# A change to a kernel

A Trainium2 kernel in Tile. Each change is traced through the code before it is run; then its result is given, and at the end why.

## The inputs

From the reference program:

~~~python
D_MODEL = 1024
BATCH = 1
SEQ = 1024
DEPTH = 1
POOL_WINDOWS = (2, 4, 8, 16)
POOL_GROUPS = len(POOL_WINDOWS)
POOL_GROUP_DIM = D_MODEL // 8
POOL_WIDTH = POOL_GROUPS * POOL_GROUP_DIM
DN_HEAD_DIM = 128
DN_HEADS = D_MODEL // 128
DN_WIDTH = DN_HEADS * DN_HEAD_DIM
CONV_WIDTH = 4
CHUNK = 64
FFN_HIDDEN = ((8 * D_MODEL // 3) + 127) // 128 * 128
N_SUBLAYERS = 3
RMS_EPS = 1e-6
L2_EPS = 1e-6
MIX_IN_SIZES = (POOL_WIDTH, DN_WIDTH, DN_WIDTH, DN_WIDTH, DN_WIDTH, DN_HEADS, DN_HEADS, D_MODEL, D_MODEL)
MIX_IN_WIDTH = int(sum(MIX_IN_SIZES))
MIX_IN_SPLITS = tuple(int(s) for s in np.cumsum(MIX_IN_SIZES)[:-1])
kernel_name = "hybrid_pool_deltanet_macaron_adaln"
_drawn_inputs = setup_inputs
def setup_inputs(seed: int = 0) -> dict:
    key = jax.random.key(seed)
    ks = jax.random.split(key, 20)
    D, L, F = D_MODEL, DEPTH, FFN_HIDDEN
    def nrm(k, shape, fan_in):
        return jax.random.normal(k, shape, jnp.float32) * fan_in ** -0.5
    x = jax.random.normal(ks[0], (BATCH, SEQ, D), jnp.float32)
    c = jax.random.normal(ks[1], (BATCH, D), jnp.float32)
    ada_w = 0.5 * nrm(ks[2], (L, D, N_SUBLAYERS * 3 * D), D)
    ada_b = 0.01 * jax.random.normal(ks[3], (L, N_SUBLAYERS * 3 * D), jnp.float32)
    norm_g = 1.0 + 0.05 * jax.random.normal(ks[4], (L, N_SUBLAYERS, D), jnp.float32)
    ffn1_w_in = nrm(ks[5], (L, D, 2 * F), D)
    ffn1_w_out = nrm(ks[6], (L, F, D), F)
    ffn2_w_in = nrm(ks[7], (L, D, 2 * F), D)
    ffn2_w_out = nrm(ks[8], (L, F, D), F)
    mix_w_in = nrm(ks[9], (L, D, MIX_IN_WIDTH), D)
    conv_w = nrm(ks[10], (L, CONV_WIDTH, 3 * DN_WIDTH), CONV_WIDTH)
    a_log = jnp.log(jax.random.uniform(ks[11], (L, DN_HEADS), jnp.float32, minval=1.0, maxval=16.0))
    dt = jnp.exp(jax.random.uniform(ks[12], (L, DN_HEADS), jnp.float32,
                                    minval=math.log(1e-3), maxval=math.log(1e-1)))
    dt_bias = dt + jnp.log(-jnp.expm1(-dt))
    dn_norm_g = 1.0 + 0.05 * jax.random.normal(ks[13], (L, DN_HEAD_DIM), jnp.float32)
    pool_w = nrm(ks[14], (L, POOL_GROUPS, POOL_GROUP_DIM, POOL_GROUP_DIM), POOL_GROUP_DIM)
    pool_scale = 1.0 + 0.1 * jax.random.normal(ks[15], (L, POOL_WIDTH), jnp.float32)
    pool_proj = nrm(ks[16], (L, POOL_WIDTH, D), POOL_WIDTH)
    dn_proj = nrm(ks[17], (L, DN_WIDTH, D), DN_WIDTH)
    mix_w_out = nrm(ks[18], (L, D, D), D)
    final_g = 1.0 + 0.05 * jax.random.normal(ks[19], (D,), jnp.float32)
    return {"x": x, "c": c, "ada_w": ada_w, "ada_b": ada_b, "norm_g": norm_g,
            "ffn1_w_in": ffn1_w_in, "ffn1_w_out": ffn1_w_out,
            "ffn2_w_in": ffn2_w_in, "ffn2_w_out": ffn2_w_out,
            "mix_w_in": mix_w_in, "conv_w": conv_w, "a_log": a_log, "dt_bias": dt_bias,
            "dn_norm_g": dn_norm_g, "pool_w": pool_w, "pool_scale": pool_scale,
            "pool_proj": pool_proj, "dn_proj": dn_proj, "mix_w_out": mix_w_out,
            "final_g": final_g}
def setup_inputs(seed=0):
    import zlib
    import numpy as np
    out = dict(_drawn_inputs(seed))
    spreads = {}
    factors = {'ada_b': 6.341, 'norm_g': 3.496, 'dn_norm_g': 8.0, 'pool_scale': 3.628}
    for name, (base, spread) in spreads.items():
        noise = np.random.default_rng([zlib.crc32(name.encode()), seed]).standard_normal(out[name].shape)
        drawn = base * np.exp(spread * noise) if base else spread * noise
        out[name] = __import__('jax').numpy.asarray(drawn.astype(out[name].dtype))
    for name, factor in factors.items():
        out[name] = (out[name] * factor).astype(out[name].dtype)
    return out
~~~

## The kernel

This version passes the check below. Parts that the changes do not touch are left out, as marked.

~~~python
from contextlib import ExitStack
from itertools import chain, cycle, islice
import numpy as np
import concourse.bass as bass
import concourse.tile as tile
from concourse import mybir
F32 = mybir.dt.float32
F32R = mybir.dt.float32r
F16 = mybir.dt.float16
AF = mybir.ActivationFunctionType
ALU = mybir.AluOpType
AX = mybir.AxisListType
P = 128
T = 1024
D = 1024
KD = D // P
HALF = 512
NH = T // HALF
NC = HALF // P
HEADS = 8
F = 2816
FT = F // P
EPS = 1e-6
NEG = -1.0e30
ESC = 256.0
C_ID, C_ONES, C_TRI, C_STRICT, C_CAUSAL, C_LEVEL = 0, 1, 2, 3, 4, 5
C_BASE = 2
RING = 1024
N_CONST = C_LEVEL + 4
V_ADAB, V_NG, V_FG, V_CONV, V_PS, V_DNG = 0, 72, 96, 104, 200, 204
V_ALOG, V_DTB, V_C, N_VEC = 205, 213, 221, 229
WEIGHT_AHEAD = 600
# ... lines 33 to 45 stand in the diff
        self.pools = pools
    def tile(self, shape, dt, **kw):
        n = (2 if dt == F16 else 4) * int(np.prod(shape[1:]))
        return self.pools[0 if n % 2048 == 0 else 1 if n % 512 == 0 else 2].tile(shape, dt, **kw)
def block(tc, ctx, xT, vec, cst, invw, ada_w, f1_in, f1_out, f2_in, f2_out, mix_in, mix_ba,
          pool_w, pool_proj, dn_proj, mix_out, outT):
    nc = tc.nc
    V, S, G, PE = nc.vector, nc.scalar, nc.gpsimd, nc.tensor
    cpool = ctx.enter_context(tc.tile_pool(name="const", bufs=1))
    xpool = ctx.enter_context(tc.tile_pool(name="x", bufs=1))
    rpad = ctx.enter_context(tc.tile_pool(name="rpad", bufs=1, side="right"))
    hpool = ctx.enter_context(tc.tile_pool(name="h", bufs=12))
    wpool = ctx.enter_context(tc.tile_pool(name="w", bufs=3))
    psum = ctx.enter_context(tc.tile_pool(name="psum", bufs=2, space=bass.MemoryType.PSUM))
    dram = ctx.enter_context(tc.tile_pool(name="dram", bufs=1, space=bass.MemoryType.DRAM))
    def bank(tag, shape=(P, HALF), dt=F32):
        return psum.tile(list(shape), dt, tag=tag, name=f"ps_{tag}",
                         bufs=1 if tag in ("scan", "oo") else 2)
    ct = cpool.tile([P, C_BASE, P], F32, name="ct")
    vt = cpool.tile([P, N_VEC], F32, name="vt")
    nc.sync.dma_start(vt, vec)
    ident, ones = ct[:, C_ID, :], ct[:, C_ONES, :]
    mhalf = cpool.tile([P, 8], F32, name="mhalf")
    mod = cpool.tile([P, 9, KD], F32, name="mod")
# ... lines 70 to 76 stand in the diff
    def phase_pool(name, side=None):
        return tc.tile_pool(name=name, bufs=1, side=side, reuse_waits="tile")
    class Ring:
        def __init__(self):
            self.slots, self.i = [], 0
        def set(self, *pools):
            self.slots, self.i = [(p, n) for p, n in pools for _ in range(n)], 0
        def __call__(self, shape, *tags):
            pool, n = self.slots[self.i % len(self.slots)]
            self.i += 1
            ts = [pool.tile([P, HALF], dt, tag=tag, name=tag, bufs=n)[:, :shape]
                  for tag, dt in tags]
            return ts if len(ts) > 1 else ts[0]
    wring, aring = Ring(), Ring()
    wring.set((wpool, 3))
    def act():
        return aring(HALF, ("act", F32))
# ... lines 94 to 100 stand in the diff
    def load(src, t=None):
        t = raw_tile(src.shape[-1]) if t is None else t
        nc.sync.dma_start(t, src)
        return t
    def weight(src, n, ahead=0):
        out = []
        with tc.high_priority(offset=ahead):
            for c in range(0, n, HALF):
                hi, lo = pair(min(n, HALF))
                split(load(src[:, c:c + min(n, HALF)]), hi, lo)
                out.append((hi, lo))
        return out
    def tiles(w, n, xs):
        return [(tuple(p[:, k % 4 * P:(k % 4 + 1) * P] for p in w[k // 4]), xs[k]) for k in range(n)]
    def mm3(ps, terms):
        for _ in mm3_steps(ps, terms):
            pass
    def mm3_steps(ps, terms):
        n, last = 0, 3 * len(terms) - 1
        for (wh, wl), (xh, xl) in terms:
            for a, b in ((wh, xh), (wh, xl), (wl, xh)):
                PE.matmul(ps, lhsT=a, rhs=b, start=n == 0, stop=n == last)
                n += 1
            yield
    def power(out, in_):
        G.tensor_tensor(out=out, in0=in_, in1=mhalf[:, :in_.shape[-1]], op=ALU.pow)
    def row_bcast(ps, cols):
        for c in range(NC):
# ... lines 129 to 135 stand in the diff
            if n < len(parts) * KD:
                (i, c), k = parts[n // KD], n % KD
                w = load(ada_w[i, :, k, c * HALF:(c + 1) * HALF])
# ... lines 139 to 145 stand in the diff
        if pool:
            S.mul(w if k else acc, w, f)
            if k:
                G.tensor_tensor(out=acc, in0=acc, in1=w, op=ALU.add)
        elif k == 0:
# ... lines 151 to 158 stand in the diff
        b = V_ADAB + i * KD + c * NC
        mc = mod[:, i, c * NC:(c + 1) * NC]
        V.tensor_tensor(out=mc, in0=ps[:, :NC], in1=vt[:, b:b + NC], op=ALU.add)
        if i % 3 == 2 and i != 5:
            V.tensor_scalar(out=mc, in0=mc, scalar1=0.5, scalar2=None, op0=ALU.mult)
    def ada_coef(s, ms=slice(0, KD)):
        V.scalar_tensor_tensor(out=coef[:, s, ms], in0=mod[:, 3 * s + 1, ms], scalar=1.0,
                               in1=vt[:, V_NG + s * KD:V_NG + (s + 1) * KD][:, ms],
                               op0=ALU.add, op1=ALU.mult)
    def squares(x, hf, sqs=None, engs=(G, V)):
        accs = [act() for _ in range(2)]
        def add(eng, a, b):
            eng.tensor_tensor(out=a, in0=a, in1=b, op=ALU.add)
        for k in range(KD):
            if k < 2:
                S.activation(accs[k], x[k][hf], AF.Square)
# ... lines 175 to 177 left out
            add(engs[k % 2], accs[k % 2], sq)
            if k == (KD - 2 if engs[0] is engs[1] else KD - 1):
                add(engs[1], accs[1], accs[0])
        return accs[1]
    def rstd_rows(acc, tag="scan", tag0="oo"):
        ps = bank(tag0)
        for c in range(NC):
            PE.matmul(ps[:, c:c + 1], lhsT=acc[:, c * P:(c + 1) * P], rhs=ones[:, 0:1],
                      start=True, stop=True)
        r = cpool.tile([P, NC], F32, tag="rstd", name="rstd", bufs=2)
        V.tensor_scalar(out=r, in0=ps[:, :NC], scalar1=1.0 / D, scalar2=EPS,
                        op0=ALU.mult, op1=ALU.add)
        power(r, r)
        rb = bank(tag, (P, NC, P))
        row_bcast(rb, r)
        return rb.rearrange("p c t -> p (c t)")
    def h_pair(hf, k):
        tag, n = ("hx", 4) if hf == 1 and k < 4 else ("h", 12)
        return tuple(hpool.tile([P, HALF], F32R, tag=tag + e, name=tag + e, bufs=n) for e in "hl")
    def norm_steps(x, s, hf, keep=False, rb=None, pool_lo=0):
        rb = rb or rstd_rows(squares(x, hf))
        for k in range(KD):
# ... lines 200 to 202 left out
            shift = mod[:, 3 * s, k:k + 1]
            hi, lo = h_pair(hf, k)
            if pool_lo and k % pool_lo == 0:
                S.activation(t, t, AF.Identity, bias=shift)
                split(t, hi, lo, G)
            else:
                S.activation(hi, t, AF.Identity, bias=shift)
                V.scalar_tensor_tensor(out=lo, in0=t, scalar=shift, in1=hi.bitcast(F32),
# ... lines 211 to 213 left out
            yield hi, lo
    def normed(h, s, hf, keep, tags=("scan", "oo")):
        total = squares(x, hf)
        if hf == 0:
            h.append([])
            steps = norm_steps(x, s, hf, keep, rstd_rows(total, *tags), 1)
            return (h[0].append(p) for p in steps)
        def rest(*tags):
            h[1] = list(norm_steps(x, s, hf, keep, rstd_rows(total, *tags)))
        h.append(rest)
    def accumulate(x, gs, ws, gate, hf, mh, steps):
        for m in range(NC):
            k = mh * NC + m
            ps = bank(PSUM_OUT[m])
            mm3(ps, [(tuple(p[:, m * P:(m + 1) * P] for p in w), g) for w, g in zip(ws, gs)])
# ... lines 229 to 235 stand in the diff
            g = {}
            def middles(pairs):
                w = {}
                for i, hf in pairs:
                    if i not in w:
                        w[i] = ins(i)
                    g[i, hf] = middle(i, hf, w[i])
            def out(hfs, steps=iter(())):
                for mh in range(NH):
                    ws = [outs(i, mh) for i in js]
                    for hf in hfs:
# ... lines 247 to 276 stand in the diff
        sums = {}
        def swiglu(pg, pu):
            t = act()
            S.activation(t, pg, AF.Silu)
            V.tensor_tensor(out=t, in0=t, in1=pu, op=ALU.mult)
            return gated(fpool, t)
        def middle(f, hf, w):
            pg, pu = bank("pj"), bank("t")
            mm3(pg, tiles(w[0], KD, h[hf]))
            mm3(pu, tiles(w[1], KD, h[hf]))
            return swiglu(pg, pu)
        def sub(out, a, b, eng=V):
            eng.tensor_tensor(out=out, in0=a, in1=b, op=ALU.subtract)
        def f32(t):
            return t.bitcast(F32)
        def h_sums():
# ... lines 293 to 295 left out
            def keep_sum(n, src, p):
                split(src, *p)
                sums[n].append(p)
            def t_pair(n):
                return tuple(pool.tile([P, HALF], F32R, tag=f"t{n}{e}", name=f"t{n}{e}", bufs=4)
                             for e in "hl")
            def sum3(k):
                keep_sum("3", nt[:, k, :], t_pair("3"))
            for k in range(4):
# ... lines 305 to 307 left out
                sub(t, h12, f32(b11h), G)
                sub(t, t, f32(b11l), G)
                keep_sum("1", t, t_pair("1"))
                yield
                h22 = act()
                G.tensor_tensor(out=h22, in0=f32(b22h), in1=f32(b22l), op=ALU.add)
                sub(h12, h22, h12, G)
                sub(h22, h22, t)
                keep_sum("2", h22, t_pair("2"))
                yield
                if k < 2:
                    sum3(k)
                    yield
            def sum4(k):
                (t2h, t2l), (b21h, b21l) = sums["2"][k], h[0][k + 4]
                t = act()
                G.tensor_tensor(out=t, in0=f32(t2h), in1=f32(t2l), op=ALU.add)
                sub(t, t, f32(b21h))
                sub(t, t, f32(b21l))
                keep_sum("4", t, h_pair(1, k))
            for f, k in ((sum4, 0), (sum4, 1), (sum3, 2), (sum3, 3), (sum4, 2), (sum4, 3)):
                f(k)
                yield
        def lead(js, middles, g):
            if first:
                first(h, js, g, swiglu, middle)
                return islice(steps, N_OUT)
            middles([(js[0], 0)])
            h[1]()
            middles([(js[1], 0)])
            middles([(js[0], 1)])
            for _ in range(N_MID):
# ... lines 340 to 406 stand in the diff
    p_dram = dram.tile([4, NH, P, HALF], F32, name="p_dram")
    q_dram = dram.tile([4, NH, P, HALF], F32, name="q_dram")
    sg_dram = dram.tile([2, KD, NH, P, HALF], F32, name="sg_dram")
    with phase_pool("ffn1") as fpool:
        aring.set((fpool, N_ACT))
        start = ExitStack()
        spool = start.enter_context(phase_pool("start", "right"))
        for k in range(KD):
            nc.sync.dma_start(x[k][0], xT[:, k, :HALF])
        nc.sync.dma_start(ct, cst[:, :C_BASE, :])
        class First:
            def __init__(self):
                self.w = {j: [[], []] for j in range(2)}
            def load(self, c):
                for j in range(2):
                    for i in range(2):
                        p = tuple(spool.tile([P, HALF], F32R, tag=f"f{e}", name=f"f{e}", bufs=8)
                                  for e in "hl")
                        split(load(f1_in[j, :, i, c * HALF:(c + 1) * HALF]), *p)
                        self.w[j][i].append(p)
            def __call__(self, h, js, g, swiglu, middle):
# ... lines 428 to 434 stand in the diff
                        for k in range(4):
                            PE.matmul(ps[j][i], lhsT=w[a][:, k * P:(k + 1) * P],
                                      rhs=h[0][4 * c + k][e], start=c == k == n == 0,
                                      stop=c == 1 and k + n == 5)
                def scaled(k):
                    V.tensor_tensor(out=nt[:, k % 4, :], in0=x[k][0], in1=rb, op=ALU.mult)
                def modulated(k):
                    t, f, shift = nt[:, k % 4, :], coef[:, 0, k:k + 1], mod[:, 0, k:k + 1]
                    hi, lo = h_pair(0, k)
                    S.activation(hi, t, AF.Identity, bias=shift, scale=f)
                    V.tensor_scalar(out=t, in0=t, scalar1=f, scalar2=shift, op0=ALU.mult, op1=ALU.add)
                    V.tensor_tensor(out=lo, in0=t, in1=hi.bitcast(F32), op=ALU.subtract)
                    return hi, lo
                def slots():
                    pool, tag, n = next(free)
                    return pool.tile([P, HALF], F32, tag=tag, name="ada_raw", bufs=n)
                for c in range(NH):
                    self.load(c)
                    for k in range(KD):
                        for i in (1, 0):
                            w = load(ada_w[i, :, k, c * HALF:(c + 1) * HALF], slots())
                            if c == i == 0:
                                for m, p in enumerate(shift):
                                    PE.matmul(p[:, :1], lhsT=w[:, m * P:(m + 1) * P], rhs=sc[:, k:k + 1],
                                              start=k == 0, stop=k == KD - 1)
                            else:
                                ada_add(accs[2 * c + i], w, k, i == 0 and k < KD - 1)
# ... lines 462 to 466 left out
                    ada_sum(1, c, accs[2 * c + 1])
                    if c == 0:
                        for m, p in enumerate(shift):
                            V.tensor_tensor(out=mod[:, 0, m:m + 1], in0=p[:, :1],
                                            in1=vt[:, V_ADAB + m:V_ADAB + m + 1], op=ALU.add)
                        ps = [[bank("pj"), bank("t")] for _ in js]
                    else:
                        ada_sum(0, c, accs[2])
                    if c == 1:
                        terms(*last)
                    ada_coef(0, slice(c * NC, (c + 1) * NC))
                    h[0].extend([modulated(c * NC + k) for k in range(NC)])
                    for j in js:
                        for i in range(2):
                            last = c, j, i
                            if c == 1 or j + i < 2:
                                terms(*last)
                sq = [spool.tile([P, HALF], F32, name=f"sq{i}") for i in range(2)]
                rb = rstd_rows(squares(x, 1, sq, (V, V)), "inv")
                for j in js:
                    g[j, 0] = swiglu(*ps[j])
                h[1].extend(norm_steps(x, 0, 1, True, rb))
                gate = ada([2], accs)
                for j in js:
                    for _ in range(KD):
                        next(gate)
                    g[j, 1] = middle(j, 1, self.w[j])
                for _ in gate:
                    pass
                start.close()
        hn = []
# ... lines 498 to 508 stand in the diff
        mixer(tc, BySize(rows, parts, odds), locals())
    with phase_pool("ffn2") as fpool:
        aring.set((fpool, N_ACT))
        hn = []
        def reload(src, t, p):
            nc.sync.dma_start(t, src)
            split(t, *p)
            return p
        with phase_pool("mout") as mo:
            wring.set((wpool, 3), (mo, 4))
            pp = [[reload(p_dram[g, hf], x[g % 3][hf],
                          tuple(mo.tile([P, HALF], F32R, tag=e, name=e, bufs=8) for e in ("ph", "pl")))
# ... lines 521 to 525 left out
                    nc.sync.dma_start(x[k][hf], x_dram[k, hf])
            def merge(m, hf, w):
                pa, pb = bank("t"), bank("pj")
                mm3(pa, tiles(w[0], 4, pp[hf]))
                mm3(pb, tiles(w[1], KD, yy[hf]))
                sa, sb = act(), act()
                nc.sync.dma_start(sa, sg_dram[0, m, hf])
                nc.sync.dma_start(sb, sg_dram[1, m, hf])
                V.tensor_tensor(out=sa, in0=sa, in1=pa, op=ALU.mult)
# ... lines 535 to 543 stand in the diff
            steps = finish_steps(hf, total)
            return steps if hf == 0 else [0 for _ in steps]
        def finish_steps(hf, total):
            rb = rstd_rows(total, "pj", "t")
            if hf == 0:
                yield
                rs = act()
                S.copy(rs, rb)
            for k in range(KD):
                g = vt[:, V_FG + k:V_FG + k + 1]
                t = x[k][hf]
                if hf == 0:
                    S.mul(t, t, g)
                    G.tensor_tensor(out=t, in0=t, in1=rs, op=ALU.mult)
# ... lines 558 to 560 left out
                yield
        ffn(fpool, x, hn, f2_in, f2_out, 8, finish)
def mixer(tc, mp, env):
    nc = tc.nc
    V, S, G, PE = nc.vector, nc.scalar, nc.gpsimd, nc.tensor
# ... lines 566 to 575 left out
    bank, weight, mm3, split, power = (
        env[n] for n in ("bank", "weight", "mm3", "split", "power"))
# ... lines 578 to 593 left out
    def half_tile(tag, bufs=1, dt=F32):
        if tag in scratch:
            ts = scratch[tag]
            ts.append(ts.pop(0))
            return ts[-1]
        return mp.tile([P, NC, P], dt, tag=tag, name=tag, bufs=bufs)
    def tmp(tag, name, n=HALF, dt=F32):
        return mp.tile([P, HALF + 16], dt, tag=tag, name=name, bufs=2)[:, :n]
# ... lines 602 to 605 left out
    def project(j, use):
        w = weight(mix_in[j], D, WEIGHT_AHEAD)
        for hf in range(NH):
            ps = bank("pj")
            yield from mm3_steps(ps, tiles(w, KD, h[hf]))
            rest = use(hf, ps)
            if rest:
                pending.append(rest)
    pending = []
    def advance():
        for p in pending[:]:
            if next(p, pending) is pending:
                pending.remove(p)
    def conv_half(j, hf, ps, head):
        part, h0 = divmod(j - 4, HEADS)
        out = head[part]
        raw = mp.tile([P, HALF + 3], F32, tag="raw", name="rawseq", bufs=3)
        if hf == 0:
            G.memset(raw[:, 0:3], 0.0)
        else:
            G.tensor_copy(raw[:, 0:3], out[0][1])
        S.copy(raw[:, 3:], ps)
        tail = None
        if hf + 1 < NH:
            tail = mp.tile([P, 3], F32, tag="tail", name="tail", bufs=4)
            G.tensor_copy(tail, raw[:, HALF:HALF + 3])
        w = vt[:, V_CONV + (j - 4) * 4:V_CONV + (j - 3) * 4]
        acc = tmp("sq", "cacc")
        V.tensor_scalar(out=acc, in0=raw[:, 0:HALF], scalar1=w[:, 0:1], scalar2=None, op0=ALU.mult)
        for i in range(1, 4):
            V.scalar_tensor_tensor(out=acc, in0=raw[:, i:i + HALF], scalar=w[:, i:i + 1],
                                   in1=acc, op0=ALU.mult, op1=ALU.add)
        o = half_tile("qkv"[part], 4)
        S.activation(o, acc.rearrange("p (c t) -> p c t", c=NC), AF.Silu)
        out.append((o, tail))
# ... lines 641 to 643 left out
    def transposed(src):
        pt = bank("t", (P, NC, P))
        for c in range(NC):
            PE.transpose(pt[:, c, :], src[:, c, :], ident)
        return pt
    def token_major(o):
        for _ in range(LAGS[0]):
            yield
        S.copy(o, transposed(o))
    def query_length(o, hd, hf):
        for _ in range(LAGS[0]):
            yield
        t = tmp("sq", "sqd").rearrange("p (c t) -> p c t", c=NC)
        S.activation(t, o, AF.Square)
        for _ in range(LAGS[2]):
            yield
        ps = bank("t", (P, NC))
        for c in range(NC):
            PE.matmul(ps[:, c:c + 1], lhsT=t[:, c, :], rhs=ones[:, 0:1], start=True, stop=True)
        V.tensor_scalar(out=qeps[:, hd, hf * NC:(hf + 1) * NC], in0=ps, scalar1=EPS,
                        scalar2=P * EPS, op0=ALU.add, op1=ALU.mult)
    def unit_length(o, head, hd, hf):
        for _ in range(LAGS[0]):
            yield
        pt = transposed(o)
        t = tmp("sq", "sqd").rearrange("p (c t) -> p c t", c=NC)
        ss = mp.tile([P, NC], F32, tag="ss", name="ss", bufs=2)
        S.activation(t, pt, AF.Square)
        V.tensor_reduce(out=ss, in_=t, axis=AX.X, op=ALU.add)
        V.tensor_scalar(out=ss, in0=ss, scalar1=EPS, scalar2=None, op0=ALU.add)
        power(ss, ss)
        for _ in range(LAGS[1]):
            yield
        t = tmp("sq", "unit").rearrange("p (c t) -> p c t", c=NC)
        V.tensor_tensor(out=t, in0=pt, in1=wide_of(ss), op=ALU.mult)
        if hd:
# ... lines 680 to 682 left out
            head[3].append(kdec)
        for _ in range(LAGS[2]):
            yield
# ... lines 686 to 697 left out
    wba = weight(mix_ba, KD * 64)[0]
    wlead = [weight(mix_in[4 + j * HEADS], D) for j in range(3)]
# ... lines 700 to 702 left out
    V.tensor_tensor(out=pick, in0=ident[:64, :units], in1=ident[:64, 32:32 + units], op=ALU.add)
    for c in range(NC):
        S.mul(grow[:, c * P:(c + 1) * P], ident[:64, :], 0.0)
    def decay_vectors():
        V.tensor_scalar(out=t1, in0=t0, scalar1=0.0, scalar2=None, op0=ALU.max)
        V.scalar_tensor_tensor(out=t0, in0=t1, scalar=-2.0, in1=t0, op0=ALU.mult, op1=ALU.add)
        S.activation(t0, t0, AF.Exp)
        V.tensor_scalar(out=t2, in0=t0, scalar1=2.0, scalar2=None, op0=ALU.add)
        V.reciprocal(t2, t2)
        V.tensor_tensor(out=t0, in0=t0, in1=t2, op=ALU.mult)
        V.tensor_tensor(out=t2, in0=t0, in1=t0, op=ALU.mult)
        V.tensor_scalar(out=gcol, in0=t2, scalar1=2.0 / 19, scalar2=2.0 / 17, op0=ALU.mult, op1=ALU.add)
# ... lines 715 to 717 left out
        V.tensor_tensor(out=gcol, in0=gcol, in1=t0, op=ALU.mult)
        V.tensor_tensor(out=gcol, in0=gcol, in1=t1, op=ALU.add)
        ea = mp.tile([P, HEADS], F32, name="ea")
        S.activation(ea, vt[:, V_ALOG:V_ALOG + HEADS], AF.Exp)
        V.scalar_tensor_tensor(out=gcol, in0=gcol, scalar=-1.0,
                               in1=ea.unsqueeze(2).to_broadcast([P, HEADS, NH * NC]),
                               op0=ALU.mult, op1=ALU.mult)
        for _ in range(DECAY_LAG):
            yield
        ps = bank("t")
        PE.matmul(ps[:, :n64], lhsT=ct[:, C_TRI - C_BASE, :], rhs=flat(gcol), start=True, stop=True)
        PE.matmul(ps[:, n64:2 * n64], lhsT=ones, rhs=flat(gcol), start=True, stop=True)
        S.copy(flat(gc), ps[:, :n64])
        S.activation(flat(egl), ps[:, n64:2 * n64], AF.Exp)
        V.tensor_tensor(out=flat(kdc), in0=ps[:, n64:2 * n64], in1=flat(gc), op=ALU.subtract)
# ... lines 733 to 736 left out
        ps = bank("t", (P, NC, P))
        for c in range(NC):
            PE.transpose(ps[:units, c, :], rows[:, c, :], ident)
        hi, lo = grow[:units, :], grow[32:32 + units, :]
        S.copy(hi, flat(ps[:units]))
        V.tensor_tensor(out=lo, in0=flat(ps[:units]), in1=hi.bitcast(F32), op=ALU.subtract)
# ... lines 743 to 745 left out
    def ba_half(hf, ps):
        ba = tmp("act", "ba")[:64, :]
        S.copy(ba, ps[:64, :])
        pt = bank("t", (P, NC, P))
        for c in range(NC):
            PE.transpose(pt[:, c, :64], ba[:, c * P:(c + 1) * P], ident[:64, :64])
        cs = slice(hf * NC, (hf + 1) * NC)
        S.activation(beta[:, :, cs].rearrange("p h c -> p c h"), pt[:, :, 0:HEADS], AF.Sigmoid)
        V.tensor_tensor(out=t0[:, :, cs].rearrange("p h c -> p c h"), in0=pt[:, :, 32:32 + HEADS],
                        in1=vt[:, V_DTB:V_DTB + HEADS].unsqueeze(1).to_broadcast([P, NC, HEADS]),
                        op=ALU.add)
    lead = [[], [], [], []]
    ps = [bank(tag) for tag in ("t", "t", "inv", "pj")]
    prods = [mm3_steps(ps[j], tiles(wlead[j], KD, h[0])) for j in range(3)]
    prods.append(mm3_steps(ps[3][:64, :], ba_terms(0)))
    for k in range(KD):
        if k == 6:
            h[1]("inv", "oo")
        for p in prods:
            next(p)
    for p in prods:
        for _ in p:
            pass
    for j in range(3):
        pending.append(conv_half(4 + j * HEADS, 0, ps[j], lead))
    ba_half(0, ps[3])
    ps = bank("pj")
    for _ in mm3_steps(ps[:64, :], ba_terms(1)):
        advance()
    ba_half(1, ps)
    pending.append(decay_vectors())
    for j in (2, 0, 1):
        ps = bank("pj")
        for _ in mm3_steps(ps, tiles(wlead[j], KD, h[1])):
            advance()
        pending.append(conv_half(4 + j * HEADS, 1, ps, lead))
# ... lines 782 to 788 left out
    def decays(hd, hf):
        cs = slice(hf * NC, (hf + 1) * NC)
        gcs, bs = gc[:, hd, cs], beta[:, hd, cs]
        gb = bank("t", (P, NC, P))
        u = hd * NH + hf
        PE.matmul(flat(gb), lhsT=pick[:, u:u + 1].to_broadcast([64, P]), rhs=grow,
# ... lines 795 to 805 left out
    def prepare(hd, hf, kq, kdec, ds, after, out):
        cs = slice(hf * NC, (hf + 1) * NC)
# ... lines 808 to 810 left out
        for c0 in range(0, NC, 2):
            pt = bank("t", (P, 2, 2, P))
            for c in (c0, c0 + 1):
                for i, t in enumerate((kt, qt)):
                    PE.matmul(pt[:, c - c0, i], lhsT=kt[:, c, :], rhs=t[:, c, :], start=True, stop=True)
# ... lines 816 to 819 left out
        ah, al = half_tile("ah", 1, F16), half_tile("al", 1, F16)
        S.copy(ah, at)
        yield
        def mm4(lhs_rhs, tag="inv"):
            ps = bank(tag, (P, NC, P))
            for c in range(NC):
                for n, (a, b) in enumerate(lhs_rhs):
                    a = a[:, c, :] if len(a.shape) == 3 else a
                    b = b[:, c, :] if len(b.shape) == 3 else b
                    PE.matmul(ps[:, c, :], lhsT=a, rhs=b, start=n == 0,
                              stop=n == len(lhs_rhs) - 1)
            return ps
        def f16(tag, bufs=1):
            return half_tile(tag, bufs, F16)
        def diff(tag, a, ps, op=ALU.subtract):
# ... lines 835 to 837 left out
        py = mm4([(ah, ident16)])
        am = [f16("am", 2)]
        V.tensor_tensor(out=am[0], in0=ah, in1=wide(level16[:, 0, :]), op=ALU.mult)
        y = f16("y16")
        V.tensor_tensor(out=y, in0=py, in1=const(C_LEVEL), op=ALU.mult)
        t = f16("t16", 2)
        V.tensor_tensor(out=t, in0=const(C_ID), in1=y, op=ALU.subtract)
        yield
# ... lines 846 to 848 left out
        V.tensor_tensor(out=qd, in0=qt, in1=egb, op=ALU.mult)
        for i in range(3):
# ... lines 851 to 853 left out
            if i < 2:
                am.append(f16("am", 2))
                V.tensor_tensor(out=am[-1], in0=ah, in1=wide(level16[:, i + 1, :]), op=ALU.mult)
            yield
# ... lines 858 to 861 left out
            yield
# ... lines 863 to 868 left out
            if i == 1:
                V.tensor_tensor(out=al, in0=at, in1=ah, op=ALU.subtract)
                after()
            yield
# ... lines 873 to 875 left out
        V.tensor_tensor(out=td, in0=t, in1=wide(ident16), op=ALU.subtract)
        pe = mm4([(ah, t), (al, t)])
        e = half_tile("er", 1, F32R)
        V.tensor_tensor(out=e, in0=pe, in1=td, op=ALU.add)
        yield
        e16 = half_tile("al", 1, F16)
        S.mul(flat(e16), flat(e).bitcast(F32), ESC)
        yield
        pv = mm4([(e16, u)])
        v1 = half_tile("v1r", 1, F32R)
        V.scalar_tensor_tensor(out=v1, in0=pv, scalar=-1.0 / ESC, in1=u, op0=ALU.mult, op1=ALU.add)
        yield
        pu = mm4([(e, v1)])
        uu = half_tile("uu", 2)
        V.tensor_tensor(out=uu, in0=u, in1=pu, op=ALU.subtract)
        out.append((kt, qd, kdec, qk, uu))
    def scan(hd, hf, v, prep, z):
        state = states.get(hd)
        kt, qd, kdec, qk, uu = prep
        po = bank("oo", (P, NC, P))
        for c in range(NC):
            n = hf * NC + c
            ps = bank("scan", (P, 3, P))
            r = v[:, c, :]
            if state is not None:
                PE.matmul(ps[:, 0, :], lhsT=kt[:, c, :], rhs=state, start=True, stop=True)
                r = mp.tile([P, P], F32, tag="r", name="r", bufs=2)
                V.scalar_tensor_tensor(out=r, in0=ps[:, 0, :], scalar=neg[:, hd, n:n + 1],
                                       in1=v[:, c, :], op0=ALU.mult, op1=ALU.add)
                yield
            PE.matmul(ps[:, 1, :], lhsT=uu[:, c, :], rhs=r, start=True, stop=True)
            vn = mp.tile([P, P], F32, tag="vn", name="vn", bufs=2)
            V.tensor_scalar(out=vn, in0=ps[:, 1, :], scalar1=beta[:, hd, n:n + 1], scalar2=None,
                            op0=ALU.mult)
            yield
            if n < NH * NC - 1:
                PE.matmul(ps[:, 2, :], lhsT=kdec[:, c, :], rhs=vn, start=True, stop=True)
            if state is not None:
                PE.matmul(po[:, c, :], lhsT=qd[:, c, :], rhs=state, start=True, stop=False)
            PE.matmul(po[:, c, :], lhsT=qk[:, c, :], rhs=vn, start=state is None, stop=True)
            if n < NH * NC - 1:
                new = mp.tile([P, P], F32, tag="state", name="state", bufs=3)
# ... lines 918 to 923 left out
            yield
# ... lines 925 to 927 left out
        so = mp.tile([P, NC], F32, tag="so", name="so", bufs=2)
        V.tensor_reduce(out=so, in_=sq, axis=AX.X, op=ALU.add)
        V.scalar_tensor_tensor(out=so, in0=so, scalar=1.0 / P, in1=qeps[:, hd, hf * NC:(hf + 1) * NC],
                               op0=ALU.mult, op1=ALU.add)
        power(so, so)
        yield
        on = half_tile("on")
        V.tensor_tensor(out=on, in0=po, in1=wide_of(so), op=ALU.mult)
        yield
        pt = bank("oo", (P, NC, P))
        for c in range(NC):
            PE.transpose(pt[:, c, :], on[:, c, :], ident)
        y = half_tile("yo")
        V.scalar_tensor_tensor(out=y, in0=pt, scalar=vt[:, V_DNG:V_DNG + 1], in1=z[hf],
                               op0=ALU.mult, op1=ALU.mult)
        nc.sync.dma_start(y_dram[hd, hf], flat(y))
    def gate_z(hd, out):
        def use(hf, ps):
            z = half_tile("z", 3)
            S.activation(flat(z), ps, AF.Silu)
            out.append(z)
# ... lines 949 to 955 left out
    def pool_group(g):
        win = 2 << g
        raws = []
        def use(hf, ps):
            raw = mp.tile([P, HALF + 16], F32, tag="raw", name="praw", bufs=3)
            if hf == 0:
                G.memset(raw[:, 0:16], 0.0)
            else:
                G.tensor_copy(raw[:, 0:16], raws[0][:, HALF:HALF + 16])
            S.copy(raw[:, 16:], ps)
            raws.append(raw)
            src = raw
            for i in range(g + 1):
                s = 1 << i
                dst = tmp("act", "wsum", HALF + 16)
                lo = 2 * s - 1
                G.tensor_tensor(out=dst[:, lo:], in0=src[:, lo:], in1=src[:, lo - s:HALF + 16 - s],
                                op=ALU.add)
                src = dst
            pool = flat(half_tile("yo"))
            V.scalar_tensor_tensor(out=pool, in0=src[:, 16:], scalar=1.0 / win, in1=raw[:, 16:],
                                   op0=ALU.mult, op1=ALU.subtract)
            if hf == 0:
                fix = mp.tile([P, 16], F32, tag="pfix", name="pfix")
                V.tensor_tensor(out=fix, in0=src[:, 16:32], in1=invt[:, g, :], op=ALU.mult)
                V.tensor_tensor(out=pool[:, 0:16], in0=fix, in1=raw[:, 16:32], op=ALU.subtract)
            nc.sync.dma_start(q_dram[g, hf], pool)
        return project(g, use)
    def pool_mix(g):
        wp = weight(pool_w[:, g, :], P, WEIGHT_AHEAD)[0]
        for hf in range(NH):
# ... lines 987 to 990 left out
            split(t, ph, pl)
            ps = bank("pj")
            yield from mm3_steps(ps, [(wp, (ph, pl))])
# ... lines 994 to 996 left out
    qkv = {0: lead}
# ... lines 998 to 1001 left out
    def run(gens):
        for g in gens:
            for _ in g:
                advance()
                yield
    for u in range(HEADS * NH + 1):
        hd, hf = divmod(u, NH)
        fill = []
        if hf == 0 and hd < HEADS:
            zs[hd] = []
            fill.append((16, gate_z(hd, zs[hd])))
        if mixes:
            fill.append((2, mixes.pop(0)))
# ... lines 1015 to 1019 left out
        elif hd + 1 < HEADS:
            fill.append((16, conv(4 + 2 * HEADS + hd + 1, qkv[hd + 1])))
# ... lines 1022 to 1024 left out
        if pools and hf == 1:
            fill.append((16, pools.pop(0)))
            mixes.append(pool_mix(4 - 1 - len(pools)))
        for _ in range(min(n, len(gates))):
            fill.append((16, gates.pop(0)))
        steps = []
        if u > 0:
            sh, sf = divmod(u - 1, NH)
            steps.append((14, scan(sh, sf, qkv[sh][2][sf][0], preps[u - 1][0], zs[sh])))
        if hd < HEADS:
# ... lines 1035 to 1040 left out
            steps.append((15, prepare(hd, hf, [qkv[hd][i][hf][0] for i in range(2)], (qkv[hd][3] or [None] * NH)[hf], ds[u], after,
                                      preps[u])))
        weave(steps, sum(n for n, _ in fill), run(g for _, g in fill))
def weave(chains, n_fill, fill):
    n = max(n for n, _ in chains)
    gens = [g for _, g in chains]
    done, given, i = object(), 0, 0
    while gens:
        gens = [g for g in gens if next(g, done) is not done]
# ... lines 1050 to 1052 left out
    for _ in fill:
        pass
def kernel(x, c, ada_w, ada_b, norm_g, ffn1_w_in, ffn1_w_out, ffn2_w_in, ffn2_w_out,
# ... lines 1056 to 1064 left out
    args = [nc.dram_tensor(n, a.shape, F32, kind="ExternalInput").ap() for n, a in arrays.items()]
    args.append(nc.dram_tensor("outT", (P, KD, T), F32, kind="ExternalOutput").ap())
# ... lines 1067 to 1128 left out
~~~

## The check

Each version is built for the chip and then run in the instruction-level simulator with its race detector on. The run must end, and the outputs must be finite and agree with the reference within bounds. A version can fail by a data race, a semaphore race, a deadlock, NaN or inf, wrong values, a read of memory that it has not written, or a refusal by the build. The simulator fills memory that was never written with NaN and refuses most reads of bytes that still belong to an earlier tile. Tile gives a tile its slot at its first write; tiles of one tag take their slots in the order in which the code first writes them, while other ready work may be reordered; a deadlock over slots is found when the kernel is built. The race detector takes semaphore waits and drains, with what follows from them, as order. Queue order serves between TensorE's matmuls and transposes, except in the row-tile case below; on another engine it does not order a compute instruction's write after an earlier compute instruction's read, whatever the distance. It also counts as data races, when nothing orders them, two engines on one PSUM bank and 32-partition quadrant, reads included; two matmuls from different row tiles of one tiling mode into one bank and quadrant; and two Pool instructions in which different Q7 cores both read or both write the same 16 partitions, the cores being counted from each operand's start partition. A wait on an engine's compute instruction covers its earlier compute instructions. Most reads of SBUF or PSUM bytes last written under another tensor's name are refused, padding included.

## Change 1, to the kernel above

~~~diff
--- before.py
+++ after.py
@@ -33,13 +33,14 @@
 ADA_LAG = 4
 LAGS = (8, 8, 3)
 DECAY_LAG = 10
-N_G = 4
+N_G = 10
+N_OP = 2
 N_ACT = 5
 N_KDEC = 5
 N_MID = 3
 N_OUT = 11
-ROW_PAD = 480
-END_PAD = 2016
+GROUP = 4
+END_PAD = 224
 PSUM_OUT = ("inv", "inv", "scan", "oo")
 class BySize:
     def __init__(self, *pools):
@@ -70,7 +71,6 @@
     coef = cpool.tile([P, 3, KD], F32, name="coef")
     sc = cpool.tile([P, KD], F32, name="sc")
     G.memset(mhalf, -0.5)
-    G.memset(cpool.tile([P, ROW_PAD // 4], F32, name="row_pad"), 0.0)
     G.memset(rpad.tile([P, END_PAD // 4], F32, name="end_pad"), 0.0)
     x = [[xpool.tile([P, HALF], F32, name=f"x{k}{hf}") for hf in range(NH)] for k in range(KD)]
     nt = xpool.tile([P, 4, HALF], F32, name="nt")
@@ -94,7 +94,7 @@
     def pair(n=HALF):
         return wring(n, ("whi", F32R), ("wlo", F32R))
     def raw_tile(n=HALF):
-        return wpool.tile([P, HALF], F32, tag="raw", name="raw", bufs=6)[:, :n]
+        return wpool.tile([P, HALF], F32, tag="raw", name="raw", bufs=7)[:, :n]
     def split(src, hi, lo, lo_eng=V):
         S.copy(hi, src)
         lo_eng.tensor_tensor(out=lo, in0=src, in1=hi.bitcast(F32), op=ALU.subtract)
@@ -129,7 +129,7 @@
             PE.matmul(ps[:, c, :], lhsT=cols[:, c:c + 1].to_broadcast([P, P]), rhs=ident,
                       start=True, stop=True)
     S.activation(sc, vt[:, V_C:V_C + KD], AF.Silu)
-    def ada(vecs, accs=None):
+    def ada(vecs, accs=None, tag="oo"):
         accs = accs or [nt[:, 2 + c, :] for c in range(NH)]
         parts = [(i, c) for i in vecs for c in range(NH)]
         for n in range(len(parts) * KD + ADA_LAG):
@@ -139,7 +139,7 @@
                 ada_add(accs[n // KD % len(accs)], w, k)
             done = n + 1 - ADA_LAG
             if done >= KD and done % KD == 0:
-                ada_sum(*parts[done // KD - 1], accs[(done // KD - 1) % len(accs)])
+                ada_sum(*parts[done // KD - 1], accs[(done // KD - 1) % len(accs)], tag)
             yield
     def ada_add(acc, w, k, pool=False):
         f = sc[:, k:k + 1]
@@ -151,8 +151,8 @@
             V.tensor_scalar(out=acc, in0=w, scalar1=f, scalar2=None, op0=ALU.mult)
         else:
             V.scalar_tensor_tensor(out=acc, in0=w, scalar=f, in1=acc, op0=ALU.mult, op1=ALU.add)
-    def ada_sum(i, c, acc):
-        ps = bank("oo")
+    def ada_sum(i, c, acc, tag="oo"):
+        ps = bank(tag)
         for m in range(NC):
             PE.matmul(ps[:, m:m + 1], lhsT=acc[:, m * P:(m + 1) * P], rhs=ones[:, 0:1],
                       start=True, stop=True)
@@ -229,7 +229,7 @@
             V.scalar_tensor_tensor(out=x[k][hf], in0=ps, scalar=mod[:, gate, k:k + 1],
                                    in1=x[k][hf], op0=ALU.mult, op1=ALU.add)
             next(steps, None)
-    def sweep(n, ins, outs, middle, x, gate, done, lead=None, pairs=None, trail=None):
+    def sweep(n, ins, outs, middle, x, gate, done=None, lead=None, between=iter(())):
         for j in range(0, n, 2):
             js = (j, j + 1)
             last = j == n - 2
@@ -247,30 +247,20 @@
                         accumulate(x, [g[i, hf] for i in js], ws, gate, hf, mh, steps)
                 for _ in steps:
                     pass
-            if last:
-                if trail:
-                    g = trail(js)
+            if lead:
+                out(range(NH), lead(js, middles, g))
+            elif last:
                 steps = None
                 for hf in range(NH):
-                    if not trail:
-                        middles([(i, hf) for i in js])
+                    middles([(i, hf) for i in js])
                     out([hf], steps or iter(()))
                     steps = done(hf)
-            elif j == 0:
-                if lead:
-                    out(range(NH), lead(js, middles, g))
-                else:
-                    middles([(i, hf) for hf in range(NH) for i in js])
-                    out(range(NH))
-            elif pairs:
-                g.update(pairs(js))
-                out((1, 0))
             else:
-                middles([(i, hf) for i in js for hf in range(NH)])
-                out(range(NH))
+                middles([(i, hf) for i in js for hf in range(NH)] if j else
+                        [(i, hf) for hf in range(NH) for i in js])
+                out(range(NH), islice(between, 4 * NC))
     def gated(fpool, t):
-        gh = fpool.tile([P, HALF], F32R, tag="gh", name="gh", bufs=N_G)
-        gl = fpool.tile([P, HALF], F32R, tag="gl", name="gl", bufs=N_G)
+        gh, gl = (fpool.tile([P, HALF], F32R, tag="g", name=n, bufs=N_G) for n in ("gh", "gl"))
         split(t, gh, gl)
         return gh, gl
     def ffn(fpool, x, h, w_in, w_out, gate, done, between=(), first=None):
@@ -340,67 +330,138 @@
                 next(steps)
             middles([(js[1], 1)])
             return islice(steps, N_OUT - N_MID)
+        def terms(ps, a, b, c, start, stop, chained):
+            for n, (u, v) in enumerate(((a[0], b[0]), (a[0], b[1]), (a[1], b[0]))):
+                PE.matmul(ps, lhsT=u[:, c * P:(c + 1) * P], rhs=v, start=start and n == 0,
+                          stop=stop and n == 2, skip_group_check=chained)
         def product(ps, src, hs, start=True):
-            hi, lo = pair()
-            split(src, hi, lo)
-            n = 0
+            w = pair()
+            split(src, *w)
             for k in range(4):
-                c = slice(k * P, (k + 1) * P)
-                for a, b in ((hi, hs[k][0]), (hi, hs[k][1]), (lo, hs[k][0])):
-                    PE.matmul(ps, lhsT=a[:, c], rhs=b, start=start and n == 0,
-                              stop=n == 11, skip_group_check=not start)
-                    n += 1
-            next(steps, None)
-        def gated_act(a, b):
-            V.tensor_tensor(out=a, in0=a, in1=b, op=ALU.mult)
-            return gated(fpool, a)
-        def both(f):
+                terms(ps, w, hs[k], k, start and k == 0, k == 3, not start)
+        def both(f, out):
             (a11, a12), (a21, a22) = [[load(w_in[f, :, i, c * HALF:(c + 1) * HALF])
                                        for c in range(2)] for i in range(2)]
             h11, h21, h22 = h[0][:4], h[0][4:], h[1][4:]
             s1, s2 = nt[:, 0, :], nt[:, 1, :]
+            def gated_tile(a, b):
+                t = fpool.tile([P, HALF], F32, tag="g", name="gf", bufs=N_G)
+                V.tensor_tensor(out=t, in0=a, in1=b, op=ALU.mult)
+                out.append(t)
             c11, c12 = bank("pj"), bank("t")
             product(c11, a11, h11)
+            yield
             u = act()
             S.copy(u, c11)
             V.tensor_tensor(out=s1, in0=a21, in1=a22, op=ALU.add)
             product(c12, s1, sums["1"])
+            yield
             v = act()
             S.copy(v, c12)
             sub(s2, s1, a11)
             product(c11, a12, h21, start=False)
+            yield
             g0 = act()
             S.activation(g0, c11, AF.Silu)
             p6 = bank("pj")
             product(p6, s2, sums["2"])
+            yield
             V.tensor_tensor(out=u, in0=u, in1=p6, op=ALU.add)
             sub(s2, a12, s2)
             product(c12, s2, h22, start=False)
+            yield
             g1 = act()
             V.tensor_tensor(out=g1, in0=u, in1=c12, op=ALU.add)
             S.activation(g1, g1, AF.Silu)
             p7 = bank("t")
             sub(s1, a11, a21)
             product(p7, s1, sums["3"])
+            yield
             V.tensor_tensor(out=u, in0=u, in1=p7, op=ALU.add)
             V.tensor_tensor(out=v, in0=u, in1=v, op=ALU.add)
-            r1 = gated_act(g1, v)
             p4 = bank("pj")
             product(p4, a22, sums["4"])
+            yield
             V.tensor_tensor(out=u, in0=u, in1=p4, op=ALU.subtract)
-            return gated_act(g0, u), r1
-        def halves(js):
-            gs = {i: both(i) for i in js}
-            return {(i, hf): gs[i][hf] for i in js for hf in range(NH)}
-        def trail(js):
+            gated_tile(g0, u)
+            gated_tile(g1, v)
+        def out_group(fs, gs, eng=V, half_done=None):
+            def w(f, mh):
+                return load(w_out[f * P:(f + 1) * P, mh * HALF:(mh + 1) * HALF])
+            def s_tile():
+                return fpool.tile([P, HALF], F32, tag="s", name="s", bufs=2)
+            ab = [(fs[i], fs[i + 1], gs[fs[i]], gs[fs[i + 1]]) for i in range(0, GROUP, 2)]
+            s2, s3 = {}, {}
+            banks, steps = None, iter(())
+            for n in (1, 6, 7, 2, 4, 5, 3):
+                if n in (1, 2, 4, 5):
+                    banks = [bank(tag) for tag in PSUM_OUT]
+                chained = n in (6, 7, 3)
+                if n == 5 and half_done:
+                    steps = half_done()
+                for p, (f0, f1, (b11, b12), (b21, b22)) in enumerate(ab):
+                    if n == 1:
+                        a, b = w(f0, 0), b11
+                    elif n == 6:
+                        a11, a21, a22 = w(f0, 0), w(f0, 1), w(f1, 1)
+                        sub(b12, b22, b12, eng)
+                        eng.tensor_tensor(out=b11, in0=b11, in1=b12, op=ALU.add)
+                        s2[p], s3[p] = s_tile(), a11
+                        sub(a11, a11, a21, eng)
+                        sub(s2[p], a22, a11, eng)
+                        a, b = s2[p], b11
+                    elif n == 7:
+                        a, b = s3[p], b12
+                    elif n == 2:
+                        a, b = w(f1, 0), b21
+                    elif n == 4:
+                        a, b = w(f1, 1), b21
+                    elif n == 5:
+                        a, a22, b = w(f0, 1), w(f1, 1), b11
+                        eng.tensor_tensor(out=a, in0=a, in1=a22, op=ALU.add)
+                    else:
+                        a, b = s2[p], b22
+                    ah, op = pair(), tuple(fpool.tile([P, HALF], F32R, tag="op" + e, name="op" + e,
+                                                      bufs=N_OP) for e in "hl")
+                    split(a, *ah)
+                    split(b, *op)
+                    if n == 2:
+                        sub(s2[p], a, s2[p], eng)
+                        sub(b21, b21, b11, eng)
+                        sub(b11, b22, b11, eng)
+                    for m in range(NC):
+                        terms(banks[m], ah, op, m, p == 0 and not chained, p == 1, chained)
+                        if p == 1:
+                            for mh, hf in {1: [(0, 0)], 6: [(0, 1)], 7: [(1, 0), (1, 1)], 2: [(0, 0)],
+                                           4: [(1, 0)], 5: [(1, 1)], 3: [(0, 1)]}[n]:
+                                k = mh * NC + m
+                                V.scalar_tensor_tensor(out=x[k][hf], in0=banks[m],
+                                                       scalar=mod[:, gate, k:k + 1], in1=x[k][hf],
+                                                       op0=ALU.mult, op1=ALU.add)
+                        next(steps, None)
+                    yield
             for _ in steps:
                 pass
-            return halves(js)
         pools = ExitStack()
         steps = chain(h_sums(), between)
-        sweep(FT, lambda f: [weight(w_in[f, :, i, :], D) for i in range(2)],
+        sweep(2, lambda f: [weight(w_in[f, :, i, :], D) for i in range(2)],
               lambda f, mh: weight(w_out[f * P:(f + 1) * P, mh * HALF:(mh + 1) * HALF], HALF)[0],
-              middle, x, gate, done, lead, halves, trail)
+              middle, x, gate, lead=lead)
+        outs = iter(())
+        for f0 in range(2, FT, GROUP):
+            fs = list(range(f0, f0 + GROUP))
+            gs = {f: [] for f in fs}
+            for i, _ in enumerate(chain(*(both(f, gs[f]) for f in fs))):
+                next(steps, None)
+                if i % 2:
+                    next(outs, None)
+            last = f0 + GROUP == FT
+            outs = out_group(fs, gs, G if last else V, (lambda: done(0)) if last else None)
+        for _ in steps:
+            pass
+        for _ in outs:
+            pass
+        done(1)
         pools.close()
     x_dram = dram.tile([KD, NH, P, HALF], F32, name="x_dram")
     y_dram = dram.tile([HEADS, NH, P, HALF], F32, name="y_dram")
@@ -428,7 +489,7 @@
                 rb = rstd_rows(squares(x, 0))
                 shift = [bank(tag) for tag in ("pj", "t", "pj", "t")]
                 accs = [spool.tile([P, HALF], F32, name=f"acc{i}") for i in range(4)]
-                free = cycle([(fpool, "gh", N_G), (fpool, "gl", N_G), (spool, "gs", 4)])
+                free = cycle([(fpool, "g", N_G), (spool, "gs", 2)])
                 def terms(c, j, i):
                     w = self.w[j][i][c]
                     for n, (a, e) in enumerate(((0, 0), (1, 0), (0, 1))):
@@ -498,11 +559,10 @@
         def done1(hf):
             if hf == 0:
                 ada_coef(1)
-                ada_coef(2)
             for k in range(KD):
                 nc.sync.dma_start(x_dram[k, hf], x[k][hf])
             return normed(hn, 1, hf, False, ("pj", "t"))
-        ffn(fpool, x, [[], []], f1_in, f1_out, 2, done1, ada([3, 4, 5, 6, 7, 8]), First())
+        ffn(fpool, x, [[], []], f1_in, f1_out, 2, done1, ada([3, 4, 5], tag="t"), First())
         h = hn
     with phase_pool("mix") as rows, phase_pool("parts") as parts, phase_pool("odds") as odds:
         wring.set((wpool, 3), (rows, 5))
@@ -535,9 +595,13 @@
                 V.tensor_tensor(out=sb, in0=sb, in1=pb, op=ALU.mult)
                 V.tensor_tensor(out=sa, in0=sa, in1=sb, op=ALU.add)
                 return gated(fpool, sa)
+            def done2(hf):
+                if hf == 0:
+                    ada_coef(2)
+                return normed(hn, 2, hf, True)
             sweep(KD, lambda m: [weight(pool_proj[m], HALF), weight(dn_proj[m], D)],
                   lambda m, mh: weight(mix_out[m * P:(m + 1) * P, mh * HALF:(mh + 1) * HALF], HALF)[0],
-                  merge, x, 5, lambda hf: normed(hn, 2, hf, True))
+                  merge, x, 5, done2, between=ada([6, 7, 8]))
         wring.set((wpool, 3))
         def finish(hf):
             total = squares(x, hf, engs=(G, V) if hf == 0 else (V, V))
~~~

### Trace

1. Hunks in order.
- Constants: `N_G` 4→10, new `N_OP`, `GROUP`, `END_PAD` 224; `row_pad` is dropped.
- `raw` bufs 6→7.
- `ada` and `ada_sum` take a PSUM tag, default "oo".
- `sweep` loses `pairs`/`trail`, gains `between`; `gated` puts gh and gl under one tag "g".
- `both` becomes a generator with 7 yields that leaves F32 tiles of tag "g".
- `out_group` is a seven-product output over banks inv, inv, scan, oo, with tags "s" and "oph"/"opl".
- The `ffn` driver runs one `sweep(2, ...)`, then groups of four.
- First: the `free` cycle is now g and gs (2).
- `done1` drops `ada_coef(2)`; ffn1 gets `ada([3, 4, 5], tag="t")`.
- The merge sweep gets `done2` and `between=ada([6, 7, 8])`.

2. Is the output algebra right? Call A11=w(f0,0), A12=w(f1,0), A21=w(f0,1), A22=w(f1,1). At n=6, b12 becomes B22-B12 (T3), b11 becomes B11+T3 (T2), `a11` becomes A11-A21 (S3), and s2 becomes A22-S3, which is A21+A22-A11 (S2). At n=2, s2 becomes A12-S2, b21 becomes B21-T2, and b11 becomes B22-T2, which is B12-B11. Sums: (0,0) gets P1+P2; (0,1) gets P1+P6 and P5+P3; (1,0) gets P1+P6+P7 and A22(B21-T2); (1,1) gets P1+P6+P7 and P5. These are the Winograd forms, so the values agree.

3. PSUM in `out_group`: n=1 opens four banks with `start` on the first matmul of p=0, and 6 and 7 go on with start false. Per the Trainium skill, a matmul without first_mm adds where the bit is set; each group owns its bank, so nothing clears it. V reads banks[m] between products and the next matmul writes after; Tile tracks that dependency. `both` and the ffn1 `ada` use pj and t only, so the banks held across yields do not meet them: inv 2, scan 1, oo 1 make exactly the four.

4. Do ten "g" slots block? A group leaves 8 tiles. `both` gives 28 items, and `outs` advances at odd i, 14 times. Tiles of f0 come after 3 advances: two free slots. Tiles of f1 come after 7: n=7 is done for both pairs, so two b12 are free. Tiles of f2 come after 10: n=4 is done, so two b21 are free. Tiles of f3 come after 14: all are free. The counts close.

5. Do seven "raw" slots block? The tightest place is i=7: a11 of pair 0 is held for n=7, four loads of f1 are live, and pair 1 loads a11 and a21; that is 7, and its a22 is an eighth. `sub(a11, a11, a21, eng)` reads only the first two of those three loads, so a21 is released without a22, and a22 takes its slot. Other ready work may be reordered around the blocked load, so this does not lock. At i=5, f0 holds only a22 beside three loads.

6. `h_sums`: the lead takes 11 of its 16 steps. Before the p7 product (item 5) five more have run, i=0 to 4, so `sums["3"]` and `sums["4"]` are full. `ada` follows in the chain, so nt[:, 2:4] is rewritten only after sum3 read it. `for _ in steps: pass` drains ada 3 to 5 before the last `outs` runs, and thus before `done(0)` calls `ada_coef(1)`.

7. At n=5 `half_done` starts on hf 0. Contributions to hf 0 come at n=1, 2, 7 and 4, all issued earlier. G in the last group touches SBUF tiles only, which is legal for it.

8. First's loads: 32 `slots()` alternate between g (10) and gs (2). Each tile is consumed by its own matmul or `ada_add`, so two slots only slow it. Eight gh/gl tiles follow, under ten.

9. Now the moved modulation: who writes mod rows 6 to 8? Only `between=ada([6, 7, 8])`. parts has 3·2=6 entries, so `range(len(parts) * KD + ADA_LAG)` is 48+4=52 steps. Sums are issued where `done = n + 1 - ADA_LAG` is a multiple of 8: n=11, 19, 27, 35, 43, 51. The last, n=51, is parts[5], which is (8, 1).

10. How many steps does the sweep give? n is KD=8, so j=0, 2, 4, 6. For j=0, 2, 4 the else branch runs `out(range(NH), islice(between, 4 * NC))`: 16 steps, matching 2 mh × 2 hf × 4 m calls of `next(steps, None)`. The drain `for _ in steps` finds the islice spent and takes nothing more from `between`. For j=6, `last` is true and out gets `steps or iter(())`, without `between`. The total is 48, covering n=0 to 47.

11. Is the remainder run elsewhere? `done2` calls only `ada_coef(2)` and `normed`; `ada_coef(2)` reads mod row 7, whose sums at n=27 and 35 did run. The second `ffn` call passes no `between`, so its chain holds only `h_sums`. The ada generator is an unnamed argument, so nothing after the sweep can advance it. Steps 48 to 51 never execute, and `ada_sum(8, 1, ...)` is never issued.

12. What is then missing? `mc = mod[:, i, c * NC:(c + 1) * NC]` with i=8, c=1 is mod[:, 8, 4:8]. `mod` is a bufs=1 const tile, and the printed setup memsets only mhalf and the pad. The removed code had all six vectors in ffn1's drained chain.

13. Who reads it? ffn2 has gate=8. `accumulate` in the lead sweep uses `scalar=mod[:, gate, k:k + 1]` with k = mh·4+m; at mh=1, k=4 to 7. `out_group` reads the same columns at n=7, 4 and 5. These bytes were never written, so the simulator holds NaN there, and x[4..7] would become NaN.

14. Weighing: the slot and bank counts close. The skipped final `ada_sum` is certain on every schedule, and the first fault met is the read of mod[:, 8, 4:8] in ffn2's first output with mh=1. NaN in the output would be its consequence, so the forecast names the unwritten read, with NaN as the nearest alternative label.

Verdict before the run: it reads memory that it has not written, or goes out of bounds (chance of passing: 4 in 100).

### Result

The version read memory that it had not written, or went out of bounds.

~~~text
RuntimeError: Attempt to read data for sbuf tensor mod_79 (id: 9) accessed memory that's uninitialized
~~~

## Trying a fix

Steps 9 to 12 found it: `mod_79` is `mod`, and columns `mod[:, 8, 4:8]` lack their write, because 48 of 52 steps of `between` run. The remainder must run before `done(0)`, since the last accumulator `nt[:, 3, :]` is likely reused by the kept norm.

~~~diff
--- before.py
+++ after.py
@@ -251,4 +251,6 @@
                 out(range(NH), lead(js, middles, g))
             elif last:
+                for _ in between:
+                    pass
                 steps = None
                 for hf in range(NH):
~~~

The drain runs n=48 to 51 ahead of the last pair's middles. It adds no load, only `ada_sum(8, 1, ...)`, whose bank "oo" was read out by the previous output. All of `mod` is then written before ffn2. The default `between` is empty, so ffn's own sweeps are unchanged. The remaining risk is a race or wrong value in ffn2's `out_group` that the stop hid; the build and the same code in ffn1 speak against it. Chance of passing: 85 in 100.

The patched version passed the check.

The run confirms that the four remaining steps supply the missing write; it was a simulator run, not one on a chip. The patch cures the fault and keeps the moved modulation. It gives up only the chance to spread those steps over the last pair's output. That `nt[:, 3, :]` is reused by the kept norm was a guess at left-out lines, marked likely. The place ahead of the `done(0)` call is not the only one: by the printed code a drain inside `done2` before `ada_coef(2)`, with the generator bound to a name, should also serve (not run).

## Why change 1 failed

The deciding rule, that a tile's bytes must be written before they are read, comes from the check and its message. Before the change all six vectors, 3 to 8, stood in the chain of ffn1, which was drained to its end, so the lagged last sum was always issued. A chip would be harmed too (not run): the code never computes those gates, so ffn2 would scale by whatever bytes lie there.

The trace in hindsight. The forecast was right, by the right cause. Steps 9 and 10 decided it, and step 11 correctly found nothing that advances the rest. Recounted, 16, 48, 52 and n=11 to 51 hold, as do step 4's advances 3, 7, 10 and 14 and step 8's 32 loads.

Step 5 leaves out the `ada` loads that share tag "raw"; each is read at once by `ada_add`, so it does not hold a slot for long. The slot doubts of steps 4, 5 and 8 were settled by the build, where a deadlock over slots is found; the other doubts of steps 3 to 8 concern code that the patched version keeps unchanged, and its pass settles them for the simulator only. Step 12 rests on the printed setup alone.

To carry over. When a lagged generator is moved from a fully drained chain into fixed-size windows, multiply the windows actually reached by their size and compare with every step of the generator, lag included. Then check that the step issuing the last write is among them, or is run elsewhere before the first read.
